# A change to a kernel

A Trainium2 kernel in raw Bass for eight cores. Each change is traced through the code before it is run; then its result is given, and at the end why.

## The inputs

From the reference program:

~~~python
D_MODEL = 2048
BATCH = 4
SEQ = 2048
DEPTH = 2
DEC_BATCH = 32
DEC_SEQ = 1
PAST_LEN = 16384
MIX_WIDTH = D_MODEL
ATTN_WIDTH = MIX_WIDTH // 2
GM_WIDTH = MIX_WIDTH - ATTN_WIDTH
HEAD_DIM = 64
N_HEADS = ATTN_WIDTH // HEAD_DIM
N_KV_HEADS = N_HEADS // 4
GQA_GROUP = N_HEADS // N_KV_HEADS
WINDOW = 128
ROPE_THETA = 10000.0
CHUNK = 128
GM_HEADS = 8
GM_HD = GM_WIDTH // GM_HEADS
D_FF = 11 * D_MODEL // 4
CONV_W = 3
KV_WIDTH = N_KV_HEADS * HEAD_DIM
IN_COLS = ATTN_WIDTH + 2 * KV_WIDTH + 2 * GM_WIDTH
EPS = 1e-6
NEG = -1e30
def setup_inputs(seed: int = 0) -> dict:
    key = jax.random.key(seed)
    ks = jax.random.split(key, 24)
    nrm = lambda k, shape, s: jax.random.normal(k, shape, dtype=jnp.float32) * s
    D = D_MODEL
    return {
        "x_prompt": nrm(ks[0], (BATCH, SEQ, D), 1.0),
        "x_sample": nrm(ks[1], (DEC_BATCH, DEC_SEQ, D), 1.0),
        "cache_k": nrm(ks[2], (DEPTH, DEC_BATCH, WINDOW, N_KV_HEADS, HEAD_DIM), 1.0),
        "cache_v": nrm(ks[3], (DEPTH, DEC_BATCH, WINDOW, N_KV_HEADS, HEAD_DIM), 1.0),
        "state_conv": nrm(ks[4], (DEPTH, DEC_BATCH, CONV_W - 1, D_FF), 1.0),
        "c_prompt": nrm(ks[5], (BATCH, D), 1.0),
        "c_sample": nrm(ks[6], (DEC_BATCH, D), 1.0),
        "w_ada": nrm(ks[7], (DEPTH, D, 6 * D), 0.3 * D ** -0.5),
        "b_ada": nrm(ks[8], (DEPTH, 6 * D), 0.02),
        "g_norm1": 1.0 + nrm(ks[9], (DEPTH, D), 0.02),
        "g_norm2": 1.0 + nrm(ks[10], (DEPTH, D), 0.02),
        "w_in": nrm(ks[11], (DEPTH, D, IN_COLS), D ** -0.5),
        "gm_gain": 1.0 + nrm(ks[12], (DEPTH, GM_WIDTH), 0.02),
        "gm_ws": nrm(ks[13], (DEPTH, GM_HEADS, CHUNK, CHUNK), CHUNK ** -0.5),
        "gm_bs": 1.0 + nrm(ks[14], (DEPTH, GM_HEADS, CHUNK), 0.02),
        "sinks": nrm(ks[15], (DEPTH, N_HEADS), 1.0),
        "w_out": nrm(ks[16], (DEPTH, MIX_WIDTH, D), MIX_WIDTH ** -0.5),
        "w_gate": nrm(ks[17], (DEPTH, D, D_FF), D ** -0.5),
        "w_up": nrm(ks[18], (DEPTH, D, D_FF), D ** -0.5),
        "conv_w": nrm(ks[19], (DEPTH, CONV_W, D_FF), CONV_W ** -0.5),
        "conv_b": nrm(ks[20], (DEPTH, D_FF), 0.02),
        "w_down": nrm(ks[21], (DEPTH, D_FF, D), D_FF ** -0.5),
        "g_final": 1.0 + nrm(ks[22], (D,), 0.02),
    }
~~~

## The kernel

This version passes the check below. Parts that the changes do not touch are left out, as marked.

~~~python
import contextlib
import numpy as np
import concourse.bass as bass
import concourse.mybir as mybir
from concourse.bass_utils import run_bass_kernel_spmd
F32 = mybir.dt.float32
BF16 = mybir.dt.bfloat16
AF = mybir.ActivationFunctionType
ALU = mybir.AluOpType
AX = mybir.AxisListType
D = 2048
NCH = 16
DFF = 5632
NFF = 44
SG = 4
C0 = 124
X0 = 252
PC = 1408
HW = PC - C0 + SG
XW = PC - X0 + SG
PAST = 16384
# ... lines 22 to 28 stand in the diff
    return list(zip(cut[:-1], cut[1:]))
TABLE = [("cT", 80), ("b", 192), ("g", 80), ("cw", 264), ("cb", 88), ("sk", 32), ("skr", 4), ("w00", 16), ("flag", 1),
# ... lines 31 to 45 left out
def slab_list():
    out = [("ada", 0, j) for j in FIRST]
# ... lines 48 to 61 stand in the diff
            if fc >= 4 and fc % 2 == 0:
                out += [("dn", l, fc // 4 - 1, (fc % 4) // 2)]
# ... lines 64 to 69 left out
SLABS = slab_list()
SLAB = {k: s for s, k in enumerate(SLABS)}
class Counts:
    def __init__(self, nc, es, noted):
        self.nc, self.es, self.noted = nc, es, noted
# ... lines 75 to 80 left out
    def up(self, name, key=None, by=1):
        sem = self.sem(name)
        self.n[name] += by
        self.now[name, key] = self.n[name]
        return sem, by
    def at(self, name, key=None):
        sem = self.sem(name)
# ... lines 88 to 99 stand in the diff
    return home, before
def emit(nc, es, noted):
    def din(name, shape):
        return nc.dram_tensor(name, list(shape), F32, kind="ExternalInput").ap()
    def dout(name, shape):
        return nc.dram_tensor(name, list(shape), F32, kind="ExternalOutput").ap()
    w_all = din("w_all", [len(SLABS), 128, 4096])
    x0_d = din("x0", [128, NCH, X0 - C0])
    x_d = din("x", [128, NCH, XW])
# ... lines 109 to 114 left out
    wsT_d = din("wsT", [2, 128, 8 * 128])
    gain_d = din("gain", [2, 1024])
# ... lines 117 to 121 left out
    gmvs_o = dout("gmvs", [2, SG, 1024])
    akeep_o = dout("akeep", [2, 128, NFF * 6])
# ... lines 124 to 135 stand in the diff
    tableb = sb("tableb_s", [128, TABBW], BF16)
    scT = sb("scT", [128, NCH, 5], BF16)
# ... lines 138 to 141 left out
    eps = sb("eps", [128, 1])
    sacc = sb("sacc", [128, NCH, SG])
# ... lines 144 to 149 stand in the diff
    def tabb(name, a=0, b=None):
        o, w = TABB[name]
        return tableb[:, o + a:o + (w if b is None else b)]
    ident, ones, mean = tabb("ident"), tabb("ones"), tabb("mean")
    bank = [es.enter_context(nc.psum_tensor("P%d" % i, [128, 512], F32)) for i in range(8)]
# ... lines 155 to 157 left out
    busy = [("banks", None)] * 8
    at_bank = {}
    def nxt():
        b = turn[0]
        turn[0] = (b + 1) % around[0]
        return b
    home, before = slab_homes(noted)
    nth = [1 + home[:s].count(home[s]) for s in range(len(SLABS))]
    finished = [0]
    def done(s, name, key):
        T.now["order", s] = finished[0]
        T.now["done", s] = (name, key)
        finished[0] += 1
# ... lines 171 to 176 stand in the diff
    def slab(s, k):
        return ring[home[s]][:, :].rearrange("p (k n) -> p k n", k=k)
    hc = lambda g: g - C0
    xc = lambda g: g - X0
    def pe_ada(l, j):
        s = SLAB["ada", l, j]
        b = nxt()
        at_bank["ada", l, j] = b
        pe_slab(s)
        pe.wait_ge(*at(*busy[b]))
        v = slab(s, 16)
        for q in range(2):
            for c in range(NCH):
                ins = pe.matmul(bank[b][:, q * 8:q * 8 + 5], v[:, c, q * 128:(q + 1) * 128], scT[:, c, :], start=(c == 0),
                                stop=(c == NCH - 1))
        ins.then_inc(*up("ada_mm", (l, j)))
        done(s, "ada_mm", (l, j))
        busy[b] = ("ada_add", (l, j))
    def dve_ada(l, j):
        b = at_bank["ada", l, j]
        dve.wait_ge(*at("ada_mm", (l, j)))
        dve.tensor_tensor(out=modT[:, l, 2 * j:2 * j + 2, :],
                          in0=bank[b][:, 0:16].rearrange("p (q n) -> p q n", q=2)[:, :, 0:5],
                          in1=tab("b", l * 96 + 2 * j, l * 96 + 2 * j + 2).unsqueeze(2).to_broadcast([128, 2, 5]),
                          op=ALU.add).then_inc(*up("ada_add", (l, j)))
    def dve_gain(l, pi):
        off = 16 if pi == 0 else 64
# ... lines 204 to 229 left out
        for name, key in ready:
# ... lines 231 to 248 left out
        busy[q] = ("nrm_sqrt", (nm, n))
# ... lines 250 to 265 left out
        for name, key in h_free:
# ... lines 267 to 302 left out
        for name, key in h_free:
# ... lines 304 to 318 left out
    def prologue():
# ... lines 320 to 349 left out
        def dve_pair(k):
# ... lines 351 to 355 left out
            for n in range(nt):
# ... lines 357 to 364 left out
                src = x0[:, ch:ch + 2, :] if a < X0 else xT[:, ch:ch + 2, xc(a):xc(b)]
# ... lines 366 to 394 left out
        def pe_side():
            pe.wait_ge(*at("scT"))
            pe.wait_ge(*at("tableb_in"))
            around[0] = 4
            for k, j in enumerate(FIRST):
                pe_ada(0, j)
                if k < 4:
                    for n in range(nt):
                        pe_mean(nt * k + n)
            around[0] = 8
# ... lines 405 to 415 left out
        def dve_side():
            dve.memset(sacc[:, :, :], 0.0).then_inc(*up("banks"))
            dve.memset(eps[:, :], EPS).then_inc(*up("eps"))
            dve.wait_ge(*at("table_in"))
            dve.tensor_scalar(out=nsk[:, :], in0=tab("sk"), scalar1=-1.0, scalar2=None, op0=ALU.mult).then_inc(*up("nsk", 0))
            dve.tensor_scalar(out=nskr[:, :], in0=tab("skr"), scalar1=-1.0, scalar2=None, op0=ALU.mult).then_inc(
                *up("nsk", 1))
            for j in FIRST[:FREE]:
                dve_ada(0, j)
            for n in range(nt):
                norm_dve_root(nm, n)
            for k in range(8):
                for j in FIRST[max(2 * k, FREE):2 * k + 2]:
                    dve_ada(0, j)
                dve_pair(k)
        def pool_side():
            pool.dma_start(out=tableb[:, :], in_=tableb_d).then_inc(*up("tableb_in", None, 16))
# ... lines 433 to 438 stand in the diff
        kb0, qb0, o0 = L["kb"], L["qb"], L["o0"]
        qh = 128 * qb0 - 4
        NK = 11 - kb0
        kvs = list(range(kb0, 11)) + ["small"]
        qs = list(range(qb0, 11)) + ["small"]
        nq = len(qs)
        WX = PC + SG - o0
        offs = [0]
        def mem(name, shape, dt=F32):
            size = int(np.prod(shape[1:])) * (4 if dt == F32 else 2)
            t = place("%s_%d" % (name, l), offs[0], shape, dt)
            offs[0] += -(-size // 32) * 32
            return t
# ... lines 452 to 455 left out
        kb = [mem("kb%d" % i, [128, 128], BF16) for i in range(2)]
# ... lines 457 to 471 left out
        o_out = offs[0]
        PT = [mem("PT%d" % i, [128, 8, 128], BF16) for i in range(2)]
# ... lines 474 to 481 stand in the diff
            if b != "small":
                return b - 1
            return 10 + l + (1 if kind == "q" else 0)
        def rows(b):
            return 8 if b == "small" else 128
        def pe_kv(p, n):
# ... lines 488 to 494 left out
            pe.wait_ge(*at(*busy[q]))
            v = slab(s, 16)
            if p == 0 and b == "small":
                pe.wait_ge(*at("h_small", l))
# ... lines 499 to 536 left out
        def pe_qtr(p, n):
# ... lines 538 to 541 left out
            src = qb[n % 2]
# ... lines 543 to 612 left out
        def pe_values(p, n):
# ... lines 614 to 630 left out
            else:
                pe.wait_ge(*at("p_T", (l, p, n, 0)))
                pe.wait_ge(*at("p_Td", (l, p, n, 1)))
                for i in range(2):
                    for par in range(2):
                        for kc in range(2):
                            ins = pe.matmul(bank[q][64 * par:64 * par + 64, i * 256:(i + 1) * 256],
                                            V[:, qs[n] - 1 - kb0 + kc, i * 64:(i + 1) * 64],
                                            PT[i][:, par * 4 + kc * 2:par * 4 + kc * 2 + 2, :], start=(kc == 0),
# ... lines 640 to 645 stand in the diff
                pe_slab(SLAB["kv", l, p])
                for t in range(len(kvs) + 1):
# ... lines 648 to 653 left out
                for t in range(nq + 4):
                    if t < nq:
                        pe_q(p, t)
                    if 0 <= t - 2 < nq:
# ... lines 658 to 663 stand in the diff
                        pe_ada(0, ada[8 * p + t - 1][2])
                    if 0 <= t - 2 < nq:
                        pe_scores(p, t - 2)
            around[0] = 8
        def act_exp(p, n):
            if qs[n] == "small":
# ... lines 670 to 672 left out
                act.activation(out=Ps[:, :], in_=bank[q][0:64, 0:136], func=AF.Exp, bias=s[0:64, 1, 0:1], scale=0.125,
                               accum_out=s[0:64, 3, 0:1]).then_inc(*up("exp", (l, p, n, 1)))
# ... lines 675 to 715 left out
        def act_o(p, n):
# ... lines 717 to 719 left out
            src = bank[q][:, 0:512].rearrange("p (c n) -> p c n", c=4)
            if b == "small":
                src = bank[q][:, 0:32].rearrange("p (c n) -> p c n", c=4)
# ... lines 723 to 726 left out
            else:
                act.activation(out=actA[:, 4 * p:4 * p + 4, ac(128 * b):ac(128 * b) + 128], in_=src,
                               func=AF.Copy).then_inc(*up("o_T", (l, p, n)))
        def act_kv(p, n):
# ... lines 731 to 735 left out
            if b in (10, "small"):
                f = vf if b == 10 else vs_
                act.activation(out=f[0:R, :], in_=bank[q][0:R, 128:256], func=AF.Copy).then_inc(*up("v_f32", (l, p, n)))
            act.activation(out=dst, in_=bank[q][0:R, 128:256], func=AF.Copy).then_inc(*up("v_copy", (l, p, n)))
        def act_kT(p, n):
# ... lines 741 to 743 left out
            act.wait_ge(*at("k_tr", (l, p, n)))
# ... lines 745 to 750 stand in the diff
            for p in range(2):
                if p:
                    act.wait_ge(*at("pv_mm", (l, p - 1, nq - 1)))
# ... lines 754 to 759 left out
                for t in range(nq + 4):
                    if 0 <= t - 3 < nq:
                        act_exp(p, t - 3)
                    if 0 <= t - 2 < nq:
# ... lines 764 to 769 stand in the diff
            x = src.rearrange("p (h a f) -> p h a f", h=nh, a=2)
            cb = tab("cos", ri * 32, ri * 32 + 32)[0:R, :].unsqueeze(1).to_broadcast([R, 2 * nh, 32])
# ... lines 772 to 778 left out
            dve.tensor_tensor(out=b[:, :, 1, :], in0=x[:, :, 0, :], in1=sn, op=ALU.mult).then_inc(*up("rope_t", key))
            dve.wait_ge(*at("rope_t", key))
            return dve.tensor_tensor(out=dst, in0=a, in1=tb[0:R, 0:64 * nh], op=ALU.add)
        def dve_small_h():
            dve.wait_ge(*at("h_act", (nm, len(TILES[nm]) - 1, 3)))
# ... lines 784 to 829 left out
        def dve_small_q(p):
            n = nq - 1
            q = at_bank["qtr", p, n]
            src = bankb[q][0:64, 0:64].rearrange("p (i r) -> p i r", i=2)
# ... lines 834 to 880 left out
        def dve_pnorm(p, n):
            for i in (1,) if qs[n] == "small" else range(2):
# ... lines 883 to 888 left out
                dve.tensor_tensor(out=s[0:R, 5, 0:w], in0=s[0:R, 3, 0:w], in1=s[0:R, 4, 0:w], op=ALU.add).then_inc(
# ... lines 890 to 897 left out
        def dve_pT(p, n):
# ... lines 899 to 902 left out
            if n:
                dve.wait_ge(*at("pv_mm", (l, p, n - 1)))
            else:
# ... lines 906 to 911 stand in the diff
            dve.memset(Qz[:, :, :], 0.0).then_inc(*up("Qz_zero", l))
            for p in range(2):
# ... lines 914 to 917 left out
                for t in range(nq + 4):
# ... lines 919 to 926 left out
                    if 0 <= t - 3 < nq:
# ... lines 928 to 936 stand in the diff
                elif l:
                    pool.wait_ge(*at("down_mm", (0, 10, 15, 2)))
                    pool.wait_ge(*at("keep_out", 0))
                pool.dma_start(out=cK[:, :, :].rearrange("p k n -> p (k n)"), in_=ckT_d[l, p]).then_inc(
                    *up("cache_in", (l, p, 0), 16))
                pool.dma_start(out=cV[:, :, :].rearrange("p k n -> p (k n)"), in_=cv_d[l, p]).then_inc(
                    *up("cache_in", (l, p), 16))
# ... lines 944 to 949 stand in the diff
                sp.wait_ge(*at("k_f32", (l, p, n10)))
                sp.dma_start(out=kwin_o[l, :, cols], in_=kf[:, :]).then_inc(*up("kv_out", (l, p, 0), 16))
                sp.wait_ge(*at("v_f32", (l, p, n10)))
                sp.dma_start(out=vwin_o[l, :, cols], in_=vf[:, :]).then_inc(*up("kv_out", (l, p, 1), 16))
                sp.wait_ge(*at("k_f32", (l, p, nsm)))
                sp.dma_start(out=kws_o[l, :, 127, cols], in_=ks_[4:8, :]).then_inc(*up("kv_out", (l, p, 2), 16))
# ... lines 956 to 962 stand in the diff
        dve.wait_ge(*at(*wait))
        ins = dve.scalar_tensor_tensor(out=xT[:, m, xc(a):xc(a) + p], in0=bank[b][:, 0:p],
                                       scalar=modT[:, l, gate + m, 0:1], in1=xT[:, m, xc(a):xc(a) + p], op0=ALU.mult,
                                       op1=ALU.add)
        if z == PC + SG:
            ins = dve.tensor_copy(out=sacc[:, m, :], in_=bank[b][:, p:w])
        ins.then_inc(*up(*mark))
    def dve_samples(l, gate, wait, key):
        dve.wait_ge(*at(*wait))
        dve.tensor_tensor(out=sacc[:, :, :], in0=sacc[:, :, :], in1=modT[:, l, gate:gate + 16, 1:5], op=ALU.mult).then_inc(
            *up("x_s1", key))
        dve.wait_ge(*at("x_s1", key))
        dve.tensor_tensor(out=xT[:, :, xc(PC):xc(PC) + SG], in0=xT[:, :, xc(PC):xc(PC) + SG], in1=sacc[:, :, :],
                          op=ALU.add).then_inc(*up("x_s2", key))
    def pe_out(l, kind, act_of, order, tiles, extra):
        seen = []
        o0 = LAYER[l]["o0"]
        for n, (j, ti) in enumerate(order):
# ... lines 981 to 986 left out
            for mi in range(4):
# ... lines 988 to 990 left out
                pe.wait_ge(*at(*busy[b]))
# ... lines 992 to 994 left out
                ins.then_inc(*up("out_mm", (l, kind, m, ti)))
# ... lines 996 to 1064 stand in the diff
                pe_slab(s)
            v = slab(s, 16)
            for ti, (a, z) in enumerate(tiles):
                q = nxt()
                at_bank["u", h, ti] = q
                pe.wait_ge(*at(*busy[q]))
                for c in range(NCH):
                    ins = pe.matmul(bank[q][:, 0:z - a], v[:, c, (h % 2) * 128:(h % 2) * 128 + 128], hT[:, c, hc(a):hc(z)],
                                    start=(c == 0), stop=(c == NCH - 1))
# ... lines 1074 to 1081 stand in the diff
                at_bank["sg", h, x] = q
                pe.wait_ge(*at(*busy[q]))
# ... lines 1084 to 1180 stand in the diff
            for h in range(8):
# ... lines 1182 to 1204 stand in the diff
            for n in [NG - 1, NG - 2] + list(range(NG - 2)):
                b = groups[n]
# ... lines 1207 to 1211 left out
                else:
                    ins = dve.scalar_tensor_tensor(out=Gall[:, :, n, :], in0=Gall[:, :, n, :], scalar=rstd[:, n, 1:2],
                                                   in1=gain[:, :].rearrange("p (h c) -> p h c", h=8), op0=ALU.mult,
# ... lines 1215 to 1237 stand in the diff
                for m in range(16):
                    dve_into_x(l, 32, m, at_bank["og", m, ti], *tiles[ti], ("out_mm", (l, "og", m, ti)),
# ... lines 1240 to 1242 left out
                if ti:
                    norm_dve_root(nm2, ti - 1)
                    norm_dve_apply(nm2, ti - 1, [("u_mm", (l, 7, 2))])
# ... lines 1246 to 1269 stand in the diff
        f0 = L["f0"]
        fw = lambda g: g - f0
        tiles = pairs(L["fcut"])
# ... lines 1273 to 1306 left out
        def pe_side():
            for fc in range(NFF):
# ... lines 1309 to 1311 left out
                dn = downs(fc)
# ... lines 1313 to 1385 left out
            dve_into_x(l, 80, m, at_bank["dn", g, m, ti], *tiles[ti], ("down_mm", (l, g, m, ti)),
                       ("down_add", (l, g, m, ti)))
# ... lines 1388 to 1410 left out
        def dve_side():
# ... lines 1412 to 1423 left out
            for fc in range(NFF):
                dn = downs(fc)
# ... lines 1426 to 1474 left out
        def pool_side():
            for key in SLABS[SLAB["gu", l, 0]:SLAB["dn", l, 10, 1] + 1]:
                pool_slab(SLAB[key])
        def sp_side():
# ... lines 1479 to 1481 left out
            sp.wait_ge(*at("state_in", l))
            sp.dma_start(out=skeep_o[l], in_=st[:, 1, :, :].rearrange("p f s -> p (f s)")).then_inc(
                *up("keep_out", (l, 0), 16))
            for k in range(4):
                sp.dma_start(out=kws_o[l, k, 0:127, :], in_=cache_k[l, k, 1:128, :]).then_inc(*up("keep_out", (l, 1, k), 16))
                sp.dma_start(out=vws_o[l, k, 0:127, :], in_=cache_v[l, k, 1:128, :]).then_inc(*up("keep_out", (l, 2, k), 16))
            sp.wait_ge(*at("akeep", (l, NFF - 1)))
            sp.dma_start(out=akeep_o[l], in_=akeep[:, :, :].rearrange("p f s -> p (f s)")).then_inc(*up("keep_out", l, 16))
            if l == 1:
                for n, (a, z) in enumerate(tiles):
                    for c4 in range(4):
                        sp.wait_ge(*at("fin_y", (n, c4)))
                        sp.dma_start(out=y_o[:, 4 * c4:4 * c4 + 4, a - f0:z - f0],
                                     in_=xT[:, 4 * c4:4 * c4 + 4, xc(a):xc(z)]).then_inc(*up("y_out", (n, c4), 16))
                sp.wait_ge(*at("y_out", (2, 3)))
                sp.wait_ge(*at("keep_out", 1))
# ... lines 1498 to 1510 stand in the diff
    first = bass.Bass("TRN2", target_bir_lowering=False)
    with contextlib.ExitStack() as es:
        noted = emit(first, es, None)
# ... lines 1514 to 1524 left out
def _slab(key, w):
    kind, l = key[0], key[1]
# ... lines 1527 to 1558 left out
    for s, key in enumerate(SLABS):
# ... lines 1560 to 1580 left out
    def putb(name, a, rows=128):
# ... lines 1582 to 1601 left out
        bi, half = ci // 2, ci % 2
# ... lines 1603 to 1643 left out
    R = res.results
# ... lines 1645 to 1653 left out
        bi, half = ci // 2, ci % 2
# ... lines 1655 to 1671 left out
~~~

## The check

Each version is built for the chip and then run in the instruction-level simulator with its race detector on. The run must end, and the outputs must be finite and agree with the reference within bounds. A version can fail by a data race, a semaphore race, a deadlock, NaN or inf, wrong values, a read of memory that it has not written, or a refusal by the build. The simulator fills memory that was never written with NaN and refuses most reads of bytes that still belong to an earlier tile.

## Change 1, to the kernel above

~~~diff
--- before.py
+++ after.py
@@ -22,7 +22,9 @@
 EPS = 1e-6
 NEG = -1e30
 NS = 4
+FAR = 2
 REGION = 48000
+AWAY = 3
 LAYER = [dict(kb=1, qb=2, o0=252, n0=252, f0=254, cut=[252, 639, 1026, 1412], fcut=[254, 639, 1026, 1412]),
          dict(kb=2, qb=3, o0=382, n0=382, f0=384, cut=[382, 727, 1070, 1412], fcut=[384, 727, 1070, 1412])]
 def pairs(cut):
@@ -48,14 +50,12 @@
     for l in range(2):
         rest = [("ada", 0, j) for j in range(16, 48)] if l == 0 else []
         for p in range(2):
-            out += [("kv", l, p), ("q", l, p, 0), ("q", l, p, 1)]
+            out += [("kv", l, p), ("q", l, p, 0), ("q", l, p, 1), ("gv", l, p, 0), ("gv", l, p, 1)]
             out += rest[8 * p:8 * p + 8]
-        out += [("oa", l, j) for j in range(4)]
-        for ps in range(2):
-            out += [("gv", l, ps, 0), ("gv", l, ps, 1)]
-            out += rest[16 + 4 * ps:20 + 4 * ps]
         for i in range(4):
-            out += [("u", l, i)] + rest[24 + 2 * i:26 + 2 * i]
+            out += [("u", l, i)] + rest[16 + i:17 + i]
+        for j in range(4):
+            out += [("oa", l, j)] + rest[20 + 3 * j:23 + 3 * j]
         out += [("og", l, j) for j in range(4)]
         for fc in range(NFF):
             out += [("gu", l, fc)]
@@ -88,12 +88,21 @@
         return sem, (self.noted[name, key] if self.noted is not None else 1)
 def slab_homes(noted):
     home, before = [], []
-    inside = [None] * NS
-    for s in range(len(SLABS)):
+    inside = [None] * (NS + 2 * FAR)
+    for s, key in enumerate(SLABS):
+        l, homes = key[1], range(NS)
+        if key in [("gu", 0, 0), ("gu", 1, 0)]:
+            inside[NS:NS + FAR] = [s] * FAR
+        elif key in [("kv", 0, 0), ("kv", 1, 0)]:
+            inside[NS + FAR:] = [s] * FAR
+        elif SLAB["gu", l, 2] <= s < SLAB["dn", l, 10, 0]:
+            homes = range(NS + FAR)
+        elif SLAB["kv", l, 0] < s < SLAB["u", l, 0]:
+            homes = list(range(NS)) + [NS + FAR, NS + FAR + 1]
         if noted is None:
             q = s % NS
         else:
-            q = min(range(NS), key=lambda i: -1 if inside[i] is None else noted["order", inside[i]])
+            q = min(homes, key=lambda i: -1 if inside[i] is None else noted["order", inside[i]])
         home.append(q)
         before.append(inside[q])
         inside[q] = s
@@ -124,12 +133,15 @@
     skeep_o = dout("skeep", [2, 128, NFF * 4])
     kws_o = dout("kws", [2, 4, 128, 256])
     vws_o = dout("vws", [2, 4, 128, 256])
+    x_keep = nc.dram_tensor("x_keep", [128, NCH - AWAY, XW], F32, kind="Internal").ap()
     T = Counts(nc, es, noted)
     up, at = T.up, T.at
     pe, act, dve, pool, sp = nc.tensor, nc.scalar, nc.vector, nc.gpsimd, nc.sync
     def sb(name, shape, dt=F32):
         return es.enter_context(nc.sbuf_tensor(name, list(shape), dt))
+    x_at = -(-nc.sbuf_base // 32) * 32
     xT = sb("xT", [128, NCH, XW])
+    print("XT", x_at, xT)
     hT = sb("hT", [128, NCH, HW], BF16)
     ring = [sb("ring%d" % i, [128, 4096], BF16) for i in range(NS)]
     table = sb("table_s", [128, TABW])
@@ -144,6 +156,12 @@
     stage0 = -(-nc.sbuf_base // 32) * 32
     def place(name, off, shape, dt=F32):
         return nc.alloc_sbuf_tensor_at(name, list(shape), dt, offset=stage0 + off)
+    ring += [place("far%d" % i, 22432 + 8192 * i, [128, 4096], BF16) for i in range(FAR)]
+    def place_away(name, off, shape, dt=F32):
+        size = int(np.prod(shape[1:])) * (4 if dt == F32 else 2)
+        assert off + size <= (NCH - AWAY) * XW * 4
+        return nc.alloc_sbuf_tensor_at(name, list(shape), dt, offset=x_at + AWAY * XW * 4 + off)
+    ring += [place_away("away%d" % i, 8192 * i, [128, 4096], BF16) for i in range(FAR)]
     def tab(name, a=0, b=None):
         o, w = TAB[name]
         return table[:, o + a:o + (w if b is None else b)]
@@ -171,6 +189,8 @@
     def pool_slab(s):
         if before[s] is not None:
             pool.wait_ge(*(at(*noted["done", before[s]]) if noted is not None else at("ada_mm", 0)))
+        if home[s] >= NS + FAR and before[s] == SLAB["kv", 1, 0]:
+            pool.wait_ge(*at("x_kept", 2))
         pool.dma_start(out=ring[home[s]][:, :], in_=w_all[s]).then_inc(T.sem("slab%d_in" % home[s]), 16)
     def pe_slab(s):
         pe.wait_ge(T.sem("slab%d_in" % home[s]), 16 * nth[s])
@@ -433,6 +453,31 @@
             for j in FIRST:
                 pool_slab(SLAB["ada", 0, j])
         sp_side(), pe_side(), act_side(), dve_side(), pool_side()
+    ACTA = 29440
+    def mixing_memory(l):
+        groups = list(range(LAYER[l]["kb"], 11)) + ["s"]
+        NG = len(groups)
+        off = [8192 * FAR]
+        def mem(name, shape, dt=F32):
+            size = int(np.prod(shape[1:])) * (4 if dt == F32 else 2)
+            t = place_away("%s_%d" % (name, l), off[0], shape, dt)
+            off[0] += -(-size // 32) * 32
+            return t
+        M = dict(groups=groups, NG=NG, ggf=mem("ggf", [128, 1024]), ggs=mem("ggs", [SG, 1024]), gain=mem("gain_t", [128, 1024]),
+                 wraw=mem("wraw", [128, 8, 128]))
+        M["rows"] = off[0] // (4 * XW)
+        M.update(wm=mem("wm", [128, 8, 128], BF16), junk=mem("junk", [128, 512], BF16), ssq=mem("ssq", [128, NG, 2]),
+                 rstd=mem("rstd", [128, NG, 2]), wsd=mem("wsd", [SG, 8, SG], BF16),
+                 Gall=mem("Gall", [128, 8, NG, 128], BF16))
+        def gelu(ps, n):
+            b = groups[n]
+            if b == "s":
+                return M["ggs"][0:SG, ps * 512:ps * 512 + 512]
+            if b == 10:
+                return M["ggf"][:, ps * 512:ps * 512 + 512]
+            return M["Gall"][:, 4 * ps:4 * ps + 4, n, :]
+        M["gelu"] = gelu
+        return M
     def attention(l):
         nm = (l, 0)
         L = LAYER[l]
@@ -474,8 +519,10 @@
         offs[0], o_end = o_out, offs[0]
         kf, ks_, vf, vs_ = [mem("st_" + c, [128, 128]) for c in ("kf", "ks", "vf", "vs")]
         offs[0] = o_end
-        actA = mem("actA", [128, 8, WX], BF16)
-        assert offs[0] <= REGION, offs[0]
+        assert offs[0] <= ACTA, offs[0]
+        actA = place("actA_%d" % l, ACTA, [128, 8, WX], BF16)
+        M = mixing_memory(l)
+        NG = M["NG"]
         ac = lambda g: g - o0
         ada = [("ada", 0, j) for j in range(16, 32)] if l == 0 else []
         def rope_index(kind, b):
@@ -640,6 +687,25 @@
                                             stop=(kc == 1))
             ins.then_inc(*up("pv_mm", (l, p, n)))
             busy[q] = ("o_T", (l, p, n))
+        def pe_gv(ps, n):
+            b = M["groups"][n]
+            R = SG if b == "s" else 128
+            q = nxt()
+            at_bank["gv", ps, n] = q
+            pe.wait_ge(*at(*busy[q]))
+            g0 = hc(PC) if b == "s" else hc(128 * b)
+            for half in range(2):
+                s = SLAB["gv", l, ps, half]
+                if n == 0:
+                    pe_slab(s)
+                v = slab(s, 8)
+                for c in range(8):
+                    ins = pe.matmul(bank[q][0:R, :], hT[:, 8 * half + c, g0:g0 + R], v[:, c, :],
+                                    start=(half == 0 and c == 0), stop=(half == 1 and c == 7))
+                if n == NG - 1:
+                    done(s, "gv_mm", (l, ps, n))
+            ins.then_inc(*up("gv_mm", (l, ps, n)))
+            busy[q] = ("gv_gelu", (l, ps, n))
         def pe_side():
             around[0], turn[0] = 6, 0
             for p in range(2):
@@ -658,6 +724,8 @@
                         pe_qtr(p, t - 2)
                     if 0 <= t - 4 < nq:
                         pe_values(p, t - 4)
+                    if 0 <= t - 3 < NG:
+                        pe_gv(p, t - 3)
                     if 0 <= t - 3 < nq:
                         pe_ptr(p, t - 3)
                     if ada and 1 <= t <= 8:
@@ -745,6 +813,15 @@
             dst = ksm[:, :, :] if b == "small" else KT[:, :, (b - kb0) * 128:(b - kb0 + 1) * 128]
             act.activation(out=dst, in_=bankb[q][:, 0:256].rearrange("p (i n) -> p i n", i=2)[:, :, 0:R],
                            func=AF.Copy).then_inc(*up("k_T", (l, p, n)))
+        def act_gelu(ps, n):
+            R = SG if M["groups"][n] == "s" else 128
+            act.wait_ge(*at("gv_mm", (l, ps, n)))
+            if l and n == ps == 0:
+                act.wait_ge(*at("x_kept", 2))
+            src = bank[at_bank["gv", ps, n]][0:R, :]
+            if M["groups"][n] not in (10, "s"):
+                src = src.rearrange("p (h c) -> p h c", h=4)
+            act.activation(out=M["gelu"](ps, n), in_=src, func=AF.Gelu_apprx_tanh).then_inc(*up("gv_gelu", (l, ps, n)))
         def act_side():
             if l:
                 act.wait_ge(*at("keep_out", 0))
@@ -764,6 +841,8 @@
                         act_qT(p, t - 2)
                     if 0 <= t - 4 < nq:
                         act_o(p, t - 4)
+                    if 0 <= t - 3 < NG:
+                        act_gelu(p, t - 3)
                     if 0 <= t - 3 < nq:
                         act_pT(p, t - 3)
         def dve_rope(key, src, dst, nh, R, ri):
@@ -906,6 +985,20 @@
                 dve.wait_ge(*at("kv_out", (l, p)))
             dve.tensor_copy(out=PT[1][:, :, :].rearrange("p c n -> p (c n)"), in_=bankb[q][:, :]).then_inc(
                 *up("p_Td", (l, p, n, 1)))
+        def dve_gv(ps, n):
+            b = M["groups"][n]
+            R = SG if b == "s" else 128
+            g = M["gelu"](ps, n)
+            flat = b in (10, "s")
+            dve.wait_ge(*at("gv_gelu", (l, ps, n)))
+            if n == ps == 0:
+                dve.memset(M["ssq"][:, :, :], 0.0).then_inc(*up("gv_zero", l))
+                dve.wait_ge(*at("gv_zero", l))
+            else:
+                dve.wait_ge(*at("gv_ssq", (l, ps, n - 1) if n else (l, ps - 1, NG - 1)))
+            o = M["junk"][0:R, :] if flat else M["junk"][0:R, :].rearrange("p (h c) -> p h c", h=4)
+            dve.scalar_tensor_tensor(out=o, in0=g, scalar=1.0, in1=g, op0=ALU.mult, op1=ALU.mult,
+                                     accum_out=M["ssq"][0:R, n, ps:ps + 1]).then_inc(*up("gv_ssq", (l, ps, n)))
         def dve_side():
             if l:
                 dve.wait_ge(*at("keep_out", 0))
@@ -928,9 +1021,11 @@
                         dve_pT(p, t - 3)
                     if ada and 1 <= t <= 8:
                         dve_ada(0, ada[8 * p + t - 1][2])
+                    if 0 <= t - 3 < NG:
+                        dve_gv(p, t - 3)
         def pool_side():
             for p in range(2):
-                for key in [("kv", l, p), ("q", l, p, 0), ("q", l, p, 1)]:
+                for key in [("kv", l, p), ("q", l, p, 0), ("q", l, p, 1), ("gv", l, p, 0), ("gv", l, p, 1)]:
                     pool_slab(SLAB[key])
                 if p:
                     pool.wait_ge(*at("pv_mm", (l, p - 1, nq - 1)))
@@ -944,6 +1039,9 @@
                 for key in ada[8 * p:8 * p + 8]:
                     pool_slab(SLAB[key])
         def sp_side():
+            sp.wait_ge(*(at("x_kept", 2) if l else at("h_small", 0)))
+            sp.dma_start(out=M["wraw"][:, :, :].rearrange("p h n -> p (h n)"), in_=wsT_d[l]).then_inc(*up("gm_in", (l, 0), 16))
+            sp.dma_start(out=M["gain"][:, :], in_=gain_d[l:l + 1, :].to_broadcast([128, 1024])).then_inc(*up("gm_in", l, 16))
             for p in range(2):
                 n10, nsm = len(kvs) - 2, len(kvs) - 1
                 cols = slice(128 * p, 128 * p + 128)
@@ -956,7 +1054,7 @@
                 sp.wait_ge(*at("v_f32", (l, p, nsm)))
                 sp.dma_start(out=vws_o[l, :, 127, cols], in_=vs_[4:8, :]).then_inc(*up("kv_out", (l, p), 16))
         pe_side(), act_side(), dve_side(), pool_side(), sp_side()
-        return actA, qs
+        return actA, qs, M
     def dve_into_x(l, gate, m, b, a, z, wait, mark):
         w = z - a
         p = w - SG if z == PC + SG else w
@@ -996,69 +1094,25 @@
                 busy[b] = ("out_add", (l, kind, m, ti))
             done(s, "out_mm", (l, kind, m, ti))
             extra(n)
-    def out_attention(l, actA, nq):
-        tiles = pairs(LAYER[l]["cut"])
-        order = [(j, ti) for j in range(4) for ti in range(3)]
-        def pe_side():
-            for p in range(2):
-                pe.wait_ge(*at("o_T", (l, p, nq - 1)))
-            pe_out(l, "oa", lambda k, a, z: actA[:, k, a:z], order, tiles, lambda n: None)
-        def dve_side():
-            dve.wait_ge(*at("ada_add", (l, 23)))
-            dve.wait_ge(*at("ada_add", (l, 16)))
-            if l == 1:
-                dve.wait_ge(*at("h_act", ((1, 0), 2, 3)))
-            for j, ti in order:
-                for mi in range(4):
-                    m = 4 * j + mi
-                    dve_into_x(l, 32, m, at_bank["oa", m, ti], *tiles[ti], ("out_mm", (l, "oa", m, ti)),
-                               ("out_add", (l, "oa", m, ti)))
-            dve_samples(l, 32, ("out_add", (l, "oa", 15, 2)), (l, "oa"))
-        def pool_side():
-            for j in range(4):
-                pool_slab(SLAB["oa", l, j])
-        pe_side(), dve_side(), pool_side()
-    def gated_mlp(l, nm2):
+    def gated_mlp(l, nm2, actA, nq, M):
         L = LAYER[l]
         gb0, qb0, o0 = L["kb"], L["qb"], L["o0"]
         nh = 128 * qb0 - o0
-        groups = list(range(gb0, 11)) + ["s"]
-        NG = len(groups)
+        groups, NG = M["groups"], M["NG"]
         WX = PC + SG - o0
         ac = lambda g: g - o0
         tiles = pairs(L["cut"])
         ada = [("ada", 0, j) for j in range(32, 48)] if l == 0 else []
-        chunk = -(-2 * WX // 32) * 32
-        head = NG * 256
-        Gall = place("Gall_%d" % l, 2 * chunk, [128, 8, NG, 128], BF16)
-        A = [place("A%d_%d" % (h, l), chunk * h if h < 2 else 2 * chunk + head * (h - 2), [128, WX], BF16)
-             for h in range(8)]
-        off = [2 * chunk + head * 8]
-        def mem(name, shape, dt=F32):
-            size = int(np.prod(shape[1:])) * (4 if dt == F32 else 2)
-            t = place("%s_%d" % (name, l), off[0], shape, dt)
-            off[0] += -(-size // 32) * 32
-            return t
-        wm = mem("wm", [128, 8, 128], BF16)
-        gain = mem("gain_t", [128, 1024])
-        ggf = mem("ggf", [128, 1024])
-        ggs = mem("ggs", [SG, 1024])
-        wraw = place("wraw_%d" % l, off[0] - 8192, [128, 8, 128])
-        junk = mem("junk", [128, 512], BF16)
-        ssq = mem("ssq", [128, NG, 2])
-        rstd = mem("rstd", [128, NG, 2])
-        wsd = mem("wsd", [SG, 8, SG], BF16)
-        assert off[0] <= REGION
+        A = [place("A%d_%d" % (h, l), -(-2 * WX // 32) * 32 * h, [128, WX], BF16) for h in range(8)]
+        wm, gain, ggf, ggs, wraw, ssq, rstd, wsd, Gall = (M[k] for k in ("wm", "gain", "ggf", "ggs", "wraw", "ssq", "rstd",
+                                                                       "wsd", "Gall"))
+        AHEAD = 3
+        rows = AWAY + M["rows"]
         banks_s = [list(range(qb0, qb0 + 4)), list(range(qb0 + 4, qb0 + 8)), list(range(qb0 + 8, 11))]
+        order_a = [(j, ti) for j in range(4) for ti in range(3)]
+        order_g = [(j, ti) for ti in range(3) for j in range(4)]
         def grows(b):
             return SG if b == "s" else 128
-        def gelu_to(ps, n):
-            b = groups[n]
-            if b == "s":
-                return ggs[0:SG, ps * 512:ps * 512 + 512]
-            if b == 10:
-                return ggf[:, ps * 512:ps * 512 + 512]
-            return Gall[:, 4 * ps:4 * ps + 4, n, :]
         def pe_u(h):
             s = SLAB["u", l, h // 2]
             if h % 2 == 0:
@@ -1074,8 +1128,8 @@
                 ins.then_inc(*up("u_mm", (l, h, ti)))
                 busy[q] = ("u_gelu", (l, h, ti))
             done(s, "u_mm", (l, h, 2))
-            if ada:
-                pe_ada(0, ada[8 + h][2])
+            if ada and h % 2:
+                pe_ada(0, ada[h // 2][2])
         def pe_spatial(h):
             for x, blocks in enumerate(banks_s):
                 q = nxt()
@@ -1084,97 +1138,83 @@
                 for k, b in enumerate(blocks):
                     o = bank[q][:, k * 128:(k + 1) * 128]
                     pe.matmul(o, sel(h), tabb("bs", l * 128, l * 128 + 128)[0:8, :], start=True, stop=False)
-                    ins = pe.matmul(o, Gall[:, h, b - gb0, :], wm[:, h, :], start=False, stop=True)
+                    ins = pe.matmul(o, M["Gall"][:, h, b - gb0, :], M["wm"][:, h, :], start=False, stop=True)
                 if x == 2:
                     o = bank[q][:, 256:256 + nh]
                     pe.matmul(o, sel(h), tabb("bs", l * 128 + 128 - nh, l * 128 + 128)[0:8, :], start=True, stop=False)
-                    pe.matmul(o, Gall[:, h, 0, :], wm[:, h, 128 - nh:128], start=False, stop=True)
+                    pe.matmul(o, M["Gall"][:, h, 0, :], M["wm"][:, h, 128 - nh:128], start=False, stop=True)
                     o = bank[q][:, 264:264 + SG]
                     pe.matmul(o, sel(h), tabb("bs", l * 128, l * 128 + 1)[0:8, :].to_broadcast([8, SG]), start=True,
                               stop=False)
-                    ins = pe.matmul(o, Gall[0:SG, h, NG - 1, :], wsd[:, h, :], start=False, stop=True)
+                    ins = pe.matmul(o, M["Gall"][0:SG, h, NG - 1, :], M["wsd"][:, h, :], start=False, stop=True)
                 ins.then_inc(*up("sg_mm", (l, h, x)))
                 busy[q] = ("sg_gate", (l, h, x))
         def pe_side():
-            for ps in range(2):
-                for n, b in enumerate(groups):
-                    R = grows(b)
-                    q = nxt()
-                    at_bank["gv", ps, n] = q
-                    pe.wait_ge(*at(*busy[q]))
-                    g0 = hc(PC) if b == "s" else hc(128 * b)
-                    for half in range(2):
-                        s = SLAB["gv", l, ps, half]
-                        if n == 0:
-                            pe_slab(s)
-                        v = slab(s, 8)
-                        for c in range(8):
-                            ins = pe.matmul(bank[q][0:R, :], hT[:, 8 * half + c, g0:g0 + R], v[:, c, :],
-                                            start=(half == 0 and c == 0), stop=(half == 1 and c == 7))
-                        if n == NG - 1:
-                            done(s, "gv_mm", (l, ps, n))
-                    ins.then_inc(*up("gv_mm", (l, ps, n)))
-                    busy[q] = ("gv_gelu", (l, ps, n))
-                    if ada and n % 2 == 1 and n < 8:
-                        pe_ada(0, ada[4 * ps + n // 2][2])
-            for h in range(9):
-                if h < 8:
-                    pe_u(h)
-                if h == 1:
+            for t in range(8 + AHEAD):
+                if t < 8:
+                    pe_u(t)
+                if t == AHEAD:
                     pe.wait_ge(*at("gv_norm", (l, NG - 3)))
                     pe.wait_ge(*at("gv_cast", (l, NG - 2)))
                     pe.wait_ge(*at("wsd", l))
                     pe.wait_ge(*at("wm", l))
-                if h:
-                    pe_spatial(h - 1)
-            pe.wait_ge(*at("sg_gate", (l, 7, 2)))
-            order = [(j, ti) for ti in range(3) for j in range(4)]
-            def beside(n):
+                if t >= AHEAD:
+                    pe_spatial(t - AHEAD)
+            def beside_a(n):
+                if ada and n % 3 == 2:
+                    for k in range(3):
+                        pe_ada(0, ada[4 + 3 * (n // 3) + k][2])
+            def beside_g(n):
                 if n == 7:
                     norm_pe(nm2, 0)
-            pe_out(l, "og", lambda k, a, z: A[k][:, a:z], order, tiles, beside)
+            for p in range(2):
+                pe.wait_ge(*at("o_T", (l, p, nq - 1)))
+            pe_out(l, "oa", lambda k, a, z: actA[:, k, a:z], order_a, tiles, beside_a)
+            pe.wait_ge(*at("sg_gate", (l, 7, 2)))
+            pe_out(l, "og", lambda k, a, z: A[k][:, a:z], order_g, tiles, beside_g)
             norm_pe(nm2, 1)
             norm_pe(nm2, 2)
         def sel(h):
             return ident[0:8, h:h + 1].to_broadcast([8, 128])
         def act_side():
-            for ps in range(2):
-                for n, b in enumerate(groups):
-                    R = grows(b)
-                    q = at_bank["gv", ps, n]
-                    act.wait_ge(*at("gv_mm", (l, ps, n)))
-                    if ps == 0 and b == 10:
-                        act.wait_ge(*at("wm", l))
-                    g = gelu_to(ps, n)
-                    src = bank[q][0:R, :]
-                    if b not in (10, "s"):
-                        src = src.rearrange("p (h c) -> p h c", h=4)
-                    act.activation(out=g, in_=src, func=AF.Gelu_apprx_tanh).then_inc(*up("gv_gelu", (l, ps, n)))
             act.wait_ge(*at("gv_sum", l))
             act.activation(out=rstd[:, :, 1], in_=rstd[:, :, 0], func=AF.Sqrt, bias=eps[:, 0:1],
                            scale=1.0 / 1024).then_inc(*up("gv_sqrt", l))
-            for n in (NG - 1, NG - 2):
-                R = grows(groups[n])
-                act.wait_ge(*at("gv_norm", (l, n)))
-                f = ggf if groups[n] == 10 else ggs
-                act.activation(out=Gall[0:R, :, n, :], in_=f[0:R, :].rearrange("p (h c) -> p h c", h=8),
-                               func=AF.Copy).then_inc(*up("gv_cast", (l, n)))
             for h in range(8):
+                if h == 1:
+                    for n in (NG - 1, NG - 2):
+                        R = grows(groups[n])
+                        act.wait_ge(*at("gv_norm", (l, n)))
+                        f = ggf if groups[n] == 10 else ggs
+                        act.activation(out=Gall[0:R, :, n, :], in_=f[0:R, :].rearrange("p (h c) -> p h c", h=8),
+                                       func=AF.Copy).then_inc(*up("gv_cast", (l, n)))
                 for ti, (a, z) in enumerate(tiles):
                     act.wait_ge(*at("u_mm", (l, h, ti)))
-                    if h >= 2 and ti == 0:
-                        act.wait_ge(*at("sg_mm", (l, h - 2, 2)))
-                    elif ti == 0:
-                        act.wait_ge(*at("out_mm", (l, "oa", 15, 2)))
+                    if h == ti == 0:
+                        act.wait_ge(*at("pv_mm", (l, 1, nq - 1)))
                     act.activation(out=A[h][:, ac(a):ac(z)], in_=bank[at_bank["u", h, ti]][:, 0:z - a],
                                    func=AF.Gelu_apprx_tanh).then_inc(*up("u_gelu", (l, h, ti)))
             for n in range(3):
-                ready = [("out_add", (l, "og", 15, n))] + ([("x_s2", (l, "og"))] if n == 2 else [("gm_out", (l, NG - 2))])
+                ready = [("out_add", (l, "og", 15, n))] + ([("x_s2", (l, "og"))] if n == 2 else [])
                 norm_act_stats(nm2, n, ready)
                 norm_act_root(nm2, n)
                 norm_act_apply(nm2, n, [("u_mm", (l, 7, 2))] if n == 0 else [])
+        def dve_gate(h):
+            for x, blocks in enumerate(banks_s):
+                q = at_bank["sg", h, x]
+                dve.wait_ge(*at("sg_mm", (l, h, x)))
+                dve.wait_ge(*at("u_gelu", (l, h, 2)))
+                if blocks:
+                    c0, c1 = ac(128 * blocks[0]), ac(128 * blocks[-1] + 128)
+                    ins = dve.tensor_tensor(out=A[h][:, c0:c1], in0=bank[q][:, 0:c1 - c0], in1=A[h][:, c0:c1], op=ALU.mult)
+                if x == 2:
+                    dve.tensor_tensor(out=A[h][:, 0:nh], in0=bank[q][:, 256:256 + nh], in1=A[h][:, 0:nh], op=ALU.mult)
+                    ins = dve.tensor_tensor(out=A[h][:, ac(PC):ac(PC) + SG], in0=bank[q][:, 264:264 + SG],
+                                            in1=A[h][:, ac(PC):ac(PC) + SG], op=ALU.mult)
+                ins.then_inc(*up("sg_gate", (l, h, x)))
         def dve_side():
-            m = 0
+            dve.wait_ge(*at("gv_ssq", (l, 1, NG - 1)))
+            dve.tensor_tensor(out=rstd[:, :, 0], in0=ssq[:, :, 0], in1=ssq[:, :, 1], op=ALU.add).then_inc(*up("gv_sum", l))
             dve.wait_ge(*at("gm_in", l))
             dve.tensor_tensor(out=wm[:, :, :], in0=wraw[:, :, :], in1=tabb("tri").unsqueeze(1).to_broadcast([128, 8, 128]),
                               op=ALU.mult).then_inc(*up("wm", l))
@@ -1182,23 +1222,6 @@
                 ins = dve.tensor_scalar(out=wsd[:, h, :], in0=ident[0:SG, 0:SG],
                                         scalar1=tab("w00", l * 8 + h, l * 8 + h + 1)[0:SG, :], scalar2=None, op0=ALU.mult)
             ins.then_inc(*up("wsd", l))
-            dve.memset(ssq[:, :, :], 0.0).then_inc(*up("gv_zero", l))
-            dve.wait_ge(*at("gv_zero", l))
-            for ps in range(2):
-                for n, b in enumerate(groups):
-                    R = grows(b)
-                    g = gelu_to(ps, n)
-                    flat = b in (10, "s")
-                    dve.wait_ge(*at("gv_gelu", (l, ps, n)))
-                    o = junk[0:R, :] if flat else junk[0:R, :].rearrange("p (h c) -> p h c", h=4)
-                    if n or ps:
-                        dve.wait_ge(*at("gv_ssq", (l, ps, n - 1) if n else (l, ps - 1, NG - 1)))
-                    dve.scalar_tensor_tensor(out=o, in0=g, scalar=1.0, in1=g, op0=ALU.mult, op1=ALU.mult,
-                                             accum_out=ssq[0:R, n, ps:ps + 1]).then_inc(*up("gv_ssq", (l, ps, n)))
-                    if ada and n % 2 == 1 and n < 8:
-                        dve_ada(0, ada[4 * ps + n // 2][2])
-            dve.wait_ge(*at("gv_ssq", (l, 1, NG - 1)))
-            dve.tensor_tensor(out=rstd[:, :, 0], in0=ssq[:, :, 0], in1=ssq[:, :, 1], op=ALU.add).then_inc(*up("gv_sum", l))
             dve.wait_ge(*at("gv_sqrt", l))
             dve.reciprocal(out=rstd[:, :, 1], in_=rstd[:, :, 1]).then_inc(*up("gv_rstd", l))
             dve.wait_ge(*at("gv_rstd", l))
@@ -1215,23 +1238,26 @@
                                                    op1=ALU.mult)
                 ins.then_inc(*up("gv_norm", (l, n)))
             if ada:
-                dve_ada(0, ada[8][2])
+                dve_ada(0, ada[0][2])
             for h in range(8):
-                if ada and h < 7:
-                    dve_ada(0, ada[9 + h][2])
-                for x, blocks in enumerate(banks_s):
-                    q = at_bank["sg", h, x]
-                    dve.wait_ge(*at("sg_mm", (l, h, x)))
-                    dve.wait_ge(*at("u_gelu", (l, h, 2)))
-                    if blocks:
-                        c0, c1 = ac(128 * blocks[0]), ac(128 * blocks[-1] + 128)
-                        ins = dve.tensor_tensor(out=A[h][:, c0:c1], in0=bank[q][:, 0:c1 - c0], in1=A[h][:, c0:c1],
-                                                op=ALU.mult)
-                    if x == 2:
-                        dve.tensor_tensor(out=A[h][:, 0:nh], in0=bank[q][:, 256:256 + nh], in1=A[h][:, 0:nh], op=ALU.mult)
-                        ins = dve.tensor_tensor(out=A[h][:, ac(PC):ac(PC) + SG], in0=bank[q][:, 264:264 + SG],
-                                                in1=A[h][:, ac(PC):ac(PC) + SG], op=ALU.mult)
-                    ins.then_inc(*up("sg_gate", (l, h, x)))
+                if ada and h % 2 == 0 and h // 2 + 1 < 4:
+                    dve_ada(0, ada[h // 2 + 1][2])
+                dve_gate(h)
+            if l == 0:
+                dve.wait_ge(*at("ada_add", (l, 23)))
+            else:
+                dve.wait_ge(*at("h_act", ((1, 0), 2, 3)))
+            for n, (j, ti) in enumerate(order_a):
+                for mi in range(4):
+                    m = 4 * j + mi
+                    if ti == 0 and m in (AWAY, rows):
+                        dve.wait_ge(*at("x_back%d" % (m > AWAY), l))
+                    dve_into_x(l, 32, m, at_bank["oa", m, ti], *tiles[ti], ("out_mm", (l, "oa", m, ti)),
+                               ("out_add", (l, "oa", m, ti)))
+                if ada and n % 3 == 2:
+                    for k in range(3):
+                        dve_ada(0, ada[4 + 3 * (n // 3) + k][2])
+            dve_samples(l, 32, ("out_add", (l, "oa", 15, 2)), (l, "oa"))
             dve_gain(l, 1)
             dve.wait_ge(*at("x_s2", (l, "oa")))
             for ti in range(3):
@@ -1246,24 +1272,22 @@
             norm_dve_root(nm2, 2)
             norm_dve_apply(nm2, 2, [])
         def pool_side():
-            for ps in range(2):
-                for half in range(2):
-                    pool_slab(SLAB["gv", l, ps, half])
-                for key in ada[4 * ps:4 * ps + 4]:
-                    pool_slab(SLAB[key])
-            for i in range(4):
-                pool_slab(SLAB["u", l, i])
-                for key in ada[8 + 2 * i:10 + 2 * i]:
-                    pool_slab(SLAB[key])
-            for j in range(4):
-                pool_slab(SLAB["og", l, j])
+            for key in SLABS[SLAB["u", l, 0]:SLAB["gu", l, 0]]:
+                pool_slab(SLAB[key])
         def sp_side():
-            sp.wait_ge(*at("out_mm", (l, "oa", 15, 2)))
-            sp.dma_start(out=wraw[:, :, :].rearrange("p h n -> p (h n)"), in_=wsT_d[l]).then_inc(*up("gm_in", (l, 0), 16))
-            sp.dma_start(out=gain[:, :], in_=gain_d[l:l + 1, :].to_broadcast([128, 1024])).then_inc(*up("gm_in", l, 16))
             for n, f, o in ((NG - 1, ggs, gmvs_o), (NG - 2, ggf, gmv_o)):
                 sp.wait_ge(*at("gv_norm", (l, n)))
                 sp.dma_start(out=o[l], in_=f[:, :]).then_inc(*up("gm_out", (l, n), 16))
+            sp.wait_ge(*at("gm_out", (l, NG - 2)))
+            sp.wait_ge(*at("gv_cast", (l, NG - 2)))
+            sp.wait_ge(*at("gv_norm", (l, NG - 3)))
+            sp.wait_ge(*at("u_mm", (l, 0, 0)))
+            for m, end, done_by in ((AWAY, rows, None), (rows, NCH, ("sg_mm", (l, 7, 2)))):
+                if done_by:
+                    sp.wait_ge(*at(*done_by))
+                src = x_keep[:, m - AWAY:end - AWAY, xc(o0):XW] if l else x_d[:, m:end, :]
+                sp.dma_start(out=xT[:, m:end, xc(o0):XW] if l else xT[:, m:end, :], in_=src).then_inc(
+                    *up("x_back%d" % (m > AWAY), l, 16))
         pe_side(), act_side(), dve_side(), pool_side(), sp_side()
     def channel_mlp(l, nm2, nm_next):
         L = LAYER[l]
@@ -1498,13 +1522,16 @@
                 sp.wait_ge(*at("kv_out", (1, 1)))
                 sp.wait_ge(*at("gm_out", (1, 8)))
             else:
-                sp.wait_ge(*at("down_mm", (0, 10, 15, 2)))
+                for ti, (a, z) in enumerate(tiles):
+                    a = max(a, LAYER[1]["o0"])
+                    sp.wait_ge(*at("x_s2", (l, "dn", 10)) if ti == 2 else at("down_add", (l, 10, 15, ti)))
+                    sp.dma_start(out=x_keep[:, :, xc(a):xc(z)], in_=xT[:, AWAY:NCH, xc(a):xc(z)]).then_inc(
+                        *up("x_kept", ti, 16))
         pe_side(), act_side(), dve_side(), pool_side(), sp_side()
     prologue()
     for l in range(2):
-        actA, qs = attention(l)
-        out_attention(l, actA, len(qs))
-        gated_mlp(l, (l, 1))
+        actA, qs, M = attention(l)
+        gated_mlp(l, (l, 1), actA, len(qs), M)
         channel_mlp(l, (l, 1), (l + 1, 0))
     return T.now
 def build():
~~~

### Trace

1. Hunks in order.
- Constants `FAR = 2`, `AWAY = 3`; `slab_list` moves `gv` into attention, and `u` ahead of `oa`.
- `slab_homes`: four extra homes, two "far", two "away".
- `x_keep` in DRAM, `x_at`, a print; the `far` and `away` ring tensors, the away ones laid over xT from row 3.
- `pool_slab`: an extra wait on `x_kept`.
- `mixing_memory`: ggf, ggs, gain, wraw, wm, Gall and others over xT.
- Attention: `actA` at 29440; `pe_gv`, `act_gelu`, `dve_gv`; Pool loads gv; SP loads wraw and gain.
- `out_attention` folded into `gated_mlp`, spatial work three heads behind, `x_back0/1` loads.
- Channel tail: SP stores xT rows 3 to 15 into `x_keep` (sem `x_kept`); the main loop passes `M`.

2. Sizes. XW = 1408 - 252 + 4 = 1160, so a row of xT is 4640 bytes, and 13 rows give 60320. The away slabs take 0 to 16384; ggf reaches 20480, ggs 24576, gain 28672, wraw 32768. `rows` = 32768 // 4640 = 7, so the absolute row is 10. Then wm reaches 34816, junk 35840, ssq 35936, rstd 36032, wsd 36096. Gall for NG = 11 is 22528 bytes, ending at 58624, below 60320. actA: WX = 1160, 8 * 2320 = 18560, ending at 29440 + 18560 = 48000, equal to REGION. Space closes.

3. Far slabs: stage bytes 22432 to 38816. A takes 8 * 2336 = 18688, so it does not meet them. actA does, but the first far load waits for `done` of ("gu", 0, 0), which PE reaches after the oa matmuls. The channel's own staging offsets are left out.

4. Slab order. SLABS has kv, q, q, gv, gv, then ada; Pool in attention loads the same sequence. In the mixing part, Pool walks `SLABS[SLAB["u", l, 0]:SLAB["gu", l, 0]]`. PE takes u(i), ada[i] at odd h, then oa(j) with ada 4+3j to 6+3j, then og. The sequences agree.

5. Could DVE wait on an ada that PE issues too late? Before `dve_gate(0)` DVE takes ada[0] and ada[1]. PE issues ada[1] after `pe_u(3)`, at t = 3, before `pe_spatial(0)`. For h = 2, ada[2] follows `pe_u(5)`, before `pe_spatial(2)`; for h = 4, ada[3] follows `pe_u(7)`, before `pe_spatial(4)`. No cycle here. In attention the PE, ACT and DVE lists all place gv(t-3) at matching trips.

6. Does A overwrite attention memory still in use? ACT waits `pv_mm (l, 1, nq - 1)` before its first A write. The kf, ks, vf, vs staging read by SP shares bytes with PT, and `dve_pT` waits `kv_out (l, p)` before its n = 0 write, which precedes that pv_mm. Closed.

7. Layer 0 use of xT rows 3 and up. The first away slab waits for done of ("kv", 0, 0); PE's kv for the small block waits `h_small`, and `dve_small_h` opens with a wait on the last `h_act`. ACT's gelu comes after gv_mm, later on PE. SP's wraw and gain loads wait `at("h_small", 0)`. All three writers follow the norm's reads.

8. Return of x. SP waits gm_out for NG-2 (32 per layer, so both stores), gv_cast, gv_norm NG-3 (the last norm) and u_mm (0, 0), after which gv matmuls are finished; then rows 3 to 9 load. Rows 10 to 15 wait for sg_mm (7, 2), the last reader of Gall and wm. DVE waits x_back0 at m = 3 and x_back1 at m = 10. In layer 1 columns xc(382) to 1160 are loaded; x_keep holds 382 to 1412 from the three tiles, first start `max(254, 382)`. Coverage closes. `x_kept` is only waited for at its total, 48, so three DMAs sharing it do no harm.

9. Layer 1 writers over xT, one by one. Who still reads xT there? The norm (1, 0) runs in the tail of channel_mlp(0) and reads the finished x. The old code shows a wait that covers its last reader: `dve.wait_ge(*at("h_act", ((1, 0), 2, 3)))` stood before DVE's layer-1 writes into xT, and the new code retains it before the oa adds.
- Away slabs: they wait for done of ("kv", 1, 0), which follows layer 1's h_small, and for x_kept. Ordered.
- ACT gelu: after gv_mm (1, 0, 0) and x_kept. Ordered.
- DVE ssq and junk: after gv_gelu. Ordered.
- SP wraw and gain: `sp.wait_ge(*(at("x_kept", 2) if l else at("h_small", 0)))`. For l = 1 only x_kept.

10. Does x_kept carry the norm's reads? The store for ti = 2 waits `at("x_s2", (l, "dn", 10))`, which says that x has been written; its completion adds only that SP's own DMA has read xT. Nothing in it waits for ACT's `h_act ((1, 0), 2, 3)`. Between the store and the wraw load SP has no other printed wait: the stores are the last statement of channel `sp_side` for l = 0, and the x_kept wait is the first of attention's.

11. Do the bytes really meet? gain is 24576 to 28672. Relative row 5 (m = 8) starts at 23200, so gain covers its columns 344 to 1159 and row m = 9's columns 0 to 207. wraw covers row 9 from column 208 to the end and row 10's first 72 columns. Tile 2 of the norm covers about g = 1026 to 1412, columns 774 to 1159, of all 16 rows: rows 8 and 9 lie inside. The sample columns 1156 to 1159 become final only with x_s2, so this tile's norm reads must come after x_s2, just where SP's store also begins. The two chains run from x_s2 side by side: store, then SP overwrite; and ACT statistics, root, apply. No semaphore joins them.

12. Does the store's duration protect the reads? Only by chance. The Trainium skill states that engines run independently and synchronise through semaphores only; a DMA's length is no order. If the write lands first, hT also becomes wrong, but the unordered pair exists on every schedule.

13. Ranking. The unordered pair of step 11 is certain. The channel staging map and the builder's treatment of overlaid or Internal tensors are not visible and show no printed fault; slab order, banks and reloads close. The forecast is a data race at layer 1: SP's load of gain and wraw into xT rows 8 to 10 against the reads of norm (1, 0).

Verdict before the run: it fails with a data race (chance of passing: 7 in 100).

### Result

The version failed with a data race.

~~~text
RaceCondition: Single-core race (core 0)
WRITE(wraw_1_21156) without proper synchronization with prior op READ(xT) which is DVE instruction #2211, but this WRITE is only synchronized with DVE instructions through #2205. The current op is SDMA packets on HWDGE queue of SP (qSPDynamicHW) engines 0,1,2,3,4,5,6,7,8,9,10,11,12,13,14,15 (#34 on engine 0).
Prior Instruction I-20829 : DVE TensorTensor out=[dt.float32@tn0_49_set:[[1552, 128], [388, 4], [1, 387]]] in=[dt.float32@xT_set+9667:[[18560, 128], [1160, 4], [1, 387]], dt.float32@rs1_52_set:[[392, 128], [0, 4], [1, 387]]] op=AluOpType.mult  update:S[nrm_t]++1
Current Instruction I-24916 :  SP DMACopy out=[dt.float32@wraw_1_21156_set:[[1024, 128], [1, 1024]]] in=[dt.float32@wsT_set+131072:[[1024, 128], [1, 1024]]] queue=qSPDynamicHW mode=Copy oob_is_err=True cce_op=AluOpType.bypass single_packet=False ant_dge_precooked=True  update:S[gm_in]+=16
~~~

## Trying a fix

Steps 9 to 11 found this fault. The write is `wraw_1` (SP, #34 on engine 0); the read is DVE #2211, rows 8 to 11 of xT from column 387, ordered only through #2205. That is tile 1, not the tile 2 of step 11. SP needs `h_small` at layer 1 too, alongside `x_kept`.

~~~diff
--- before.py
+++ after.py
@@ -1040,5 +1040,7 @@
                     pool_slab(SLAB[key])
         def sp_side():
-            sp.wait_ge(*(at("x_kept", 2) if l else at("h_small", 0)))
+            sp.wait_ge(*at("h_small", l))
+            if l:
+                sp.wait_ge(*at("x_kept", 2))
             sp.dma_start(out=M["wraw"][:, :, :].rearrange("p h n -> p (h n)"), in_=wsT_d[l]).then_inc(*up("gm_in", (l, 0), 16))
             sp.dma_start(out=M["gain"][:, :], in_=gain_d[l:l + 1, :].to_broadcast([128, 1024])).then_inc(*up("gm_in", l, 16))
~~~

`dve_small_h` begins after `h_act (nm, last tile, 3)`, so `h_small` follows every read by norm (1, 0) on DVE and ACT and orders both the wraw and the gain load. It needs only SP work issued earlier, so no cycle appears, and no count or space changes. The away slabs and gelu already follow `h_small` through PE. The remaining risk is a second fault in layer 1, mostly the far slabs against channel staging that is left out. Chance of passing: 77 in 100.

The patched version passed the check.

The pass confirms that the missing order was the fault; the patched version was not run on a chip. The patch cures it for both loads, which stand behind the same wait. That `h_small` follows every norm read rests on its left-out increment and on the left-out lines of the norm. Given up is any overlap of the two loads with norm (1, 0) and with what DVE does up to `h_small`. Waiting for `h_act ((1, 0), 2, 3)`, beside `x_kept`, would be another way; it was not run.

## Why change 1 failed

The rule is in the code and the Trainium skill's overview: engines are ordered only by semaphores, and unsynchronised access to one memory is a real hazard. Before the change `wraw` and `gain` stood in stage memory, not over xT, and their loads waited for `out_mm` of "oa". A chip could norm weights in place of x; not run there.

The trace in hindsight. The forecast was right. Step 10 decided it: nothing in `x_kept` waits for the norm's last reads. It carries DVE's work only as far as the waits in front of the stores reach, which the message puts at #2205. Step 11's bytes recount correctly: `gain` from row 8 column 344, `wraw` from row 9 column 208 to row 10 column 71.

Step 11 is incomplete in "ACT statistics, root, apply", which names no DVE work: the reported read is on DVE, and `norm_dve_root` and `norm_dve_apply` are printed names. It argued from the last tile alone, while the run stopped at the middle one, which was unordered too.

Step 6 closes the staging on printed lines: it is 4 * 512 = 2048 bytes and lies on PT[0], and though the `dve_pT` copy writes PT[1], it first waits for `kv_out`, and PE waits for its `p_Td` ahead of `pv_mm`.

The patched version's pass settles for the simulator what step 13 left open on the channel staging map and the overlaid tensors, and bears out the trace on space, slab order and the x reload.

To carry over. When a change lays new buffers over a live tensor, check each first write into them against every earlier reader and writer of that tensor on every engine. A wait for a copy of the tensor to finish orders the copy's own read and what was ordered before the copy, but no other reader that runs beside it.
